# Hybrid layer of memory attention, delta-rule recurrence, forget-gate attention and output projection

A Trainium2 kernel in Tile, and a series of changes to it. Each change is traced through the code, then its result is given.

The kernel streams its weights, `wL` excepted, through `wsplit`, which loads a `raw` tile on the sync queue and splits it into a high part `wh` on the scalar engine and a low part `wl` on the vector engine; TensorE then accumulates three products per contraction tile in a `pj` bank, or in a `bg` bank for `lora`. `mem_phase` splits the memory and the input into high and low tiles and computes memory attention, and `mix_phase` runs six groups of the recurrence and of the forget-gate attention. Each gated output of 128 rows goes by `put_y` to one slice of eight DRAM tiles `ydram`, except the last pair's, which is kept in `self.last`. `split_y` reads the slices back, splits them into `yh` and `yl`, and `out_phase` projects, normalises and adds the residual. Tracked reads and writes order the engines and DMAs, and a tile waits for a free slot of its tag, while weight loads are given a priority offset of 2000, or 0 in the first `wN` projection.

## The inputs

The reference program's inputs, by name, type and shape:

~~~text
x: float32 [1, 256, 4096]
mem: float32 [1, 256, 4096]
g_pre: float32 [1, 4096]
w_in: float32 [1, 4096, 14616]
mu_rwkv: float32 [1, 4864]
w0: float32 [1, 1536]
w_decay_up: float32 [1, 128, 1536]
a0: float32 [1, 1536]
w_iclr_up: float32 [1, 128, 1536]
k_k: float32 [1, 1536]
k_a: float32 [1, 1536]
r_k: float32 [1, 24, 64]
ln_x_w: float32 [1, 1536]
ln_x_b: float32 [1, 1536]
b_f: float32 [1, 24]
g_mem: float32 [1, 4096]
w_mem_kv: float32 [1, 4096, 2048]
w_out: float32 [1, 4096, 4096]
g_post: float32 [1, 4096]
~~~

## The kernel

This version passes the check below.

~~~python
from contextlib import ExitStack
import numpy as np
import concourse.bass as bass
import concourse.tile as tile
from concourse import mybir
F32 = mybir.dt.float32
F32R = mybir.dt.float32r
AF = mybir.ActivationFunctionType
ALU = mybir.AluOpType
AX = mybir.AxisListType
PSUM = bass.MemoryType.PSUM
P = 128
T = 256
D = 4096
KT = D // P
HD = 64
NH = 24
NPAIR = NH // 2
WID = NH * HD
CH = 64
NCH = T // CH
RMS_EPS = 1e-6
GN_EPS = 64e-5
DECAY_C = float(np.exp(-0.5))
NEG = -3.0e38
O_R, O_K, O_V, O_WL, O_AL = 0, 1536, 3072, 4608, 4736
O_GR, O_FQ, O_FK, O_FV, O_FL, O_GF, O_MQ, O_GM = (
    4864, 6400, 7936, 9472, 11008, 11032, 12568, 13592)
def _tiles_order():
    t = [("mem", 128 * i) for i in range(8)]
    for h in range(4):
        t += [("in", O_MQ + 256 * h + 128 * j) for j in range(2)]
        t += [("in", O_GM + 256 * h + 128 * j) for j in range(2)]
    t += [("in", O_WL), ("in", O_AL)]
    for g in range(6):
        for o in (O_R, O_K, O_V, O_GR):
            t += [("in", o + 256 * g + 128 * j) for j in range(2)]
        for p in (2 * g, 2 * g + 1):
            t += [("in", o + 128 * p) for o in (O_FQ, O_FK, O_GF)]
    return t
W_TILES = _tiles_order()
W_INDEX = {k: i for i, k in enumerate(W_TILES)}
Y_ORDER = list(range(24, 32)) + list(range(0, 24))
C_ID, C_MASK, C_CAUS, C_BLK, C_TRI, C_X0, C_ONE, C_SEL, C_END = 0, 128, 256, 384, 512, 640, 896, 1024, 1048
def _constants():
    c = np.zeros((P, C_END), np.float32)
    i = np.arange(P)
    c[:, C_ID:C_ID + P] = np.eye(P)
    s, t = (i % CH)[:, None], np.arange(CH)[None, :]
    c[:, C_MASK:C_MASK + CH] = s < t
    c[:, C_MASK + CH:C_MASK + 2 * CH] = s <= t
    c[:, C_CAUS:C_CAUS + P] = np.where(i[None, :] <= i[:, None], 0.0, NEG)
    c[:, C_BLK:C_BLK + P] = (i[:, None] // HD) == (i[None, :] // HD)
    c[:, C_TRI:C_TRI + P] = i[:, None] <= i[None, :]
    dup = (i % 32) // 8
    x0 = np.zeros((P, 32, 8), np.float32)
    for d in range(4):
        for k in range(8):
            x0[dup == d, d * 8 + k, k] = 1.0
    c[:, C_X0:C_X0 + 256] = x0.reshape(P, 256)
    c[:, C_ONE:C_ONE + P] = 1.0
    for k in range(NH):
        c[k, C_SEL + k] = c[NH + k, C_SEL + k] = 1.0
    return c
_PCOLS = [("g_pre", 32), ("g_mem", 32), ("mu_rwkv", 38), ("w0", 12), ("a0", 12), ("k_k", 12),
          ("k_a", 12), ("r_k", 12), ("ln_x_w", 12), ("ln_x_b", 12)]
P_OFF = {}
_o = 0
for _n, _w in _PCOLS:
    P_OFF[_n] = _o
    _o += _w
P_END = _o
def pack(inputs):
    f = {k: np.ascontiguousarray(v) for k, v in inputs.items()}
    w_in = f["w_in"].reshape(D, -1)
    w_mem = f["w_mem_kv"].reshape(D, -1)
    w_out = f["w_out"].reshape(D, D)
    x = f["x"].reshape(T, D)
    mem = f["mem"].reshape(T, D)
    wT = np.empty((len(W_TILES), P, KT, P), np.float32)
    for i, (src, off) in enumerate(W_TILES):
        w = w_in if src == "in" else w_mem
        wT[i] = w[:, off:off + P].reshape(KT, P, P).transpose(1, 0, 2)
    wN = np.empty((2, P, KT, 512), np.float32)
    for i in range(2):
        wN[i] = w_mem[:, 1024 + 512 * i:1536 + 512 * i].reshape(KT, P, 512).transpose(1, 0, 2)
    wV = np.empty((6, P, KT, 256), np.float32)
    for i in range(6):
        wV[i] = w_in[:, O_FV + 256 * i:O_FV + 256 * i + 256].reshape(KT, P, 256).transpose(1, 0, 2)
    wO = np.empty((8, P, KT, 512), np.float32)
    wo = w_out.reshape(KT, P, D)[Y_ORDER]
    for i in range(8):
        wO[i] = wo[:, :, 512 * i:512 * i + 512].transpose(1, 0, 2)
    wL = np.ascontiguousarray(w_in[:, O_FL:O_FL + NH].reshape(KT, P, NH).transpose(1, 0, 2))
    lora = np.stack([f["w_decay_up"].reshape(P, 6, 256), f["w_iclr_up"].reshape(P, 6, 256)], axis=2)
    par = np.concatenate([f[n].reshape(w, P).T for n, w in _PCOLS], axis=1)
    return {
        "x": x, "mem": mem,
        "xT": np.ascontiguousarray(x.T.reshape(KT, P, T).transpose(1, 0, 2)),
        "memT": np.ascontiguousarray(mem.T.reshape(KT, P, T).transpose(1, 0, 2)),
        "wT": wT, "wN": wN, "wV": wV, "wO": wO, "wL": wL,
        "lora": np.ascontiguousarray(lora),
        "par": np.ascontiguousarray(par),
        "b_f": f["b_f"].reshape(1, NH),
        "g_post": f["g_post"].reshape(1, D),
        "cst": _constants(),
    }
def f32(ap):
    return ap.bitcast(F32)
class Layer:
    def __init__(self, tc, a, ctx, dbg=None):
        self.tc, self.nc, self.a, self.dbg = tc, tc.nc, a, dbg or {}
        pool = lambda **k: ctx.enter_context(tc.tile_pool(**k))
        self.cp = pool(name="cp", bufs=1)
        self.wp = pool(name="wp", bufs=3)
        self.p4 = pool(name="p4", bufs=16)
        dr = pool(name="dr", bufs=1, space=bass.MemoryType.DRAM)
        self.ydram = [dr.tile([P, 4, T], F32, name=f"yd{i}") for i in range(8)]
        self.ncum = dr.tile([NH, T], F32, name="ncum")
        self.pj = pool(name="pj", bufs=4, space=PSUM)
        self.bg = pool(name="bg", bufs=4, space=PSUM)
    def slot(self, name, dt=F32):
        return self.p4.tile([P, 4, T], dt, tag="p4", name=name)
    def psb(self, name):
        return self.bg.tile([P, 512], F32, tag="bg", name=name)
    def setup(self):
        nc, cp = self.nc, self.cp
        self.cst = cp.tile([P, C_END], F32, name="cst")
        self.par = cp.tile([P, P_END], F32, name="par")
        self.eps = cp.tile([P, 2], F32, name="eps")
        nc.vector.memset(self.eps[:, 0:1], RMS_EPS)
        nc.vector.memset(self.eps[:, 1:2], GN_EPS)
        self.ident = self.cst[:, C_ID:C_ID + P]
        self.blk = self.cst[:, C_BLK:C_BLK + P]
        self.ones = self.cst[:, C_ONE:C_ONE + P]
    def prm(self, name, i, rows=slice(0, P)):
        o = P_OFF[name] + i
        return self.par[rows, o:o + 1]
    def wsplit(self, src, shape, name):
        nc = self.nc
        raw = self.wp.tile(shape, F32, tag="raw", name=f"raw{name}", bufs=4)
        nc.sync.dma_start(raw, src)
        wh = self.wp.tile(shape, F32R, tag="wh", name=f"wh{name}")
        wl = self.wp.tile(shape, F32R, tag="wl", name=f"wl{name}")
        nc.scalar.activation(wh, raw, AF.Copy)
        nc.vector.tensor_tensor(wl, raw, f32(wh), ALU.subtract)
        return wh, wl
    def proj_t(self, key, xs, name):
        nc = self.nc
        i = W_INDEX[key]
        ps = self.pj.tile([P, 512], F32, tag="pj", name=f"pj{name}")
        o = ps[:, 0:T]
        for j in range(4):
            with self.tc.high_priority(offset=self.ahead):
                wh, wl = self.wsplit(self.a["wT"][i, :, 8 * j:8 * j + 8, :], [P, 8, P], f"{name}_{j}")
            for k in range(8):
                kt = 8 * j + k
                xh, xl = (s[kt // 4][:, kt % 4, :] for s in xs)
                nc.tensor.matmul(o, wh[:, k, :], xh, start=(kt == 0), stop=False)
                nc.tensor.matmul(o, wh[:, k, :], xl, start=False, stop=False)
                nc.tensor.matmul(o, wl[:, k, :], xh, start=False, stop=(kt == KT - 1))
        return o
    def proj_n(self, src, xs, name, pre=None):
        nc = self.nc
        nco = src.shape[2]
        kc = 1024 // nco
        ps = [self.pj.tile([P, 512], F32, tag="pj", name=f"pn{name}_{t}")[:, 0:nco] for t in range(2)]
        for j in range(KT // kc):
            if pre:
                pre(kc * j)
            with self.tc.high_priority(offset=self.ahead):
                wh, wl = self.wsplit(src[:, kc * j:kc * j + kc, :], [P, kc, nco], f"n{name}_{j}")
            for k in range(kc):
                kt = kc * j + k
                for t in range(2):
                    xh, xl = (s[kt // 4][:, kt % 4, P * t:P * t + P] for s in xs)
                    nc.tensor.matmul(ps[t], xh, wh[:, k, :], start=(kt == 0), stop=False)
                    nc.tensor.matmul(ps[t], xh, wl[:, k, :], start=False, stop=False)
                    nc.tensor.matmul(ps[t], xl, wh[:, k, :], start=False, stop=(kt == KT - 1))
        return ps
    def rstd_of(self, src, pool, name):
        nc = self.nc
        ss = self.cp.tile([P, 2, 4], F32, name=f"ss{name}")
        for t in range(2):
            for q in range(4):
                st = pool.tile([P, 1024], F32, tag="xraw", name=f"nat{name}{t}{q}", bufs=3)
                nc.sync.dma_start(st, src[P * t:P * t + P, 1024 * q:1024 * q + 1024])
                nc.scalar.activation(st, st, AF.Square, accum_out=ss[:, t, q:q + 1])
        r = self.cp.tile([P, 2], F32, name=f"r{name}")
        nc.vector.tensor_reduce(r, ss, AX.X, ALU.add)
        nc.scalar.activation(r, r, AF.Sqrt, bias=self.eps[:, 0:1], scale=1.0 / D)
        nc.vector.reciprocal(r, r)
        dg = pool.tile([P, T], F32, tag="dg", name=f"dg{name}", bufs=1)
        for t in range(2):
            nc.vector.tensor_scalar(dg[:, P * t:P * t + P], self.ident, r[:, t:t + 1], None, ALU.mult)
        ps = self.psb(f"rb{name}")
        nc.tensor.matmul(ps[:, 0:T], self.ones, dg, start=True, stop=True)
        rb = pool.tile([P, T], F32, tag="rb", name=f"rb{name}", bufs=2)
        nc.scalar.activation(rb, ps[:, 0:T], AF.Copy)
        return r, rb
    def put_y(self, kt, y, g, pool):
        yt = pool.tile([P, T], F32, tag="yt", name=f"yt{kt}", bufs=2)
        self.nc.vector.tensor_tensor(yt, y, g, ALU.mult)
        self.nc.sync.dma_start(self.ydram[kt // 4][:, kt % 4, :], yt)
    def mem_phase(self):
        nc, tc, a = self.nc, self.tc, self.a
        with tc.tile_pool(name="pm", bufs=2) as pm:
            mh = [self.slot(f"mh{i}", F32R) for i in range(8)]
            ml = [pm.tile([P, 4, T], F32R, tag="ml", name=f"ml{i}", bufs=8) for i in range(8)]
            def split(i, src, g, h, l, rb):
                raw = pm.tile([P, 4, T], F32, tag="xraw", name=f"{g}raw{i}", bufs=3)
                nc.sync.dma_start(raw, src[:, 4 * i:4 * i + 4, :])
                for k in range(4):
                    sc = self.prm(g, 4 * i + k)
                    if rb is None:
                        nc.scalar.activation(h[:, k, :], raw[:, k, :], AF.Copy, scale=sc)
                        nc.vector.scalar_tensor_tensor(l[:, k, :], raw[:, k, :], sc, f32(h[:, k, :]),
                                                       ALU.mult, ALU.subtract)
                    else:
                        nc.vector.scalar_tensor_tensor(raw[:, k, :], raw[:, k, :], sc, rb,
                                                       ALU.mult, ALU.mult)
                        nc.scalar.activation(h[:, k, :], raw[:, k, :], AF.Copy)
                        nc.vector.tensor_tensor(l[:, k, :], raw[:, k, :], f32(h[:, k, :]), ALU.subtract)
            ms = (mh, ml)
            nc.sync.dma_start(self.par, a["par"])
            mk = [pm.tile([P, 4, T], F32, name=f"mk{i}", bufs=1) for i in range(2)]
            mv = [pm.tile([P, 4, T], F32, name=f"mv{i}", bufs=1) for i in range(2)]
            ahead, self.ahead = self.ahead, 0
            for i in range(2):
                pre = (lambda kt: kt % 4 == 0 and split(kt // 4, a["memT"], "g_mem", mh[kt // 4], ml[kt // 4], None)
                       ) if i == 0 else None
                ps = self.proj_n(a["wN"][i], ms, f"mv{i}", pre)
                if i == 0:
                    nc.sync.dma_start(self.cst, a["cst"])
                    rm, rmb = self.rstd_of(a["mem"], pm, "m")
                    self.ahead = ahead
                for t in range(2):
                    o = mv[t].rearrange("p a b -> p (a b)")[:, 512 * i:512 * i + 512]
                    nc.scalar.activation(o, ps[t], AF.Copy, scale=rm[:, t:t + 1])
            rx, rxb = self.rstd_of(a["x"], pm, "x")
            xh, xl = [], []
            self.xs = (xh, xl)
            def x_piece(i):
                xh.append(self.slot(f"xh{i}", F32R))
                xl.append(self.slot(f"xl{i}", F32R))
                split(i, a["xT"], "g_pre", xh[i], xl[i], rxb)
            for i in range(8):
                ps = self.proj_t(("mem", 128 * i), ms, f"mk{i}")
                nc.vector.tensor_tensor(mk[i // 4][:, i % 4, :], ps, rmb, ALU.mult)
                if i % 2 == 1:
                    x_piece(i // 2)
            for i in range(4, 8):
                x_piece(i)
            self.cum = self.forget_gates(pm)
            for h in range(4):
                q = pm.tile([P, 2, T], F32, tag="q", name=f"mq{h}", bufs=2)
                g = pm.tile([P, 2, T], F32, tag="g", name=f"mg{h}", bufs=2)
                for j in range(2):
                    ps = self.proj_t(("in", O_MQ + 256 * h + 128 * j), self.xs, f"mq{h}{j}")
                    nc.scalar.activation(q[:, j, :], ps, AF.Copy, scale=1.0 / 16.0)
                for j in range(2):
                    ps = self.proj_t(("in", O_GM + 256 * h + 128 * j), self.xs, f"gm{h}{j}")
                    nc.scalar.activation(g[:, j, :], ps, AF.Silu)
                sp = self.psb(f"ms{h}")
                sv = sp.rearrange("p (t m) -> p t m", t=2)
                for t in range(2):
                    for j in range(2):
                        c = 2 * h + j
                        nc.tensor.matmul(sv[:, t, :], q[:, j, P * t:P * t + P], mk[c // 4][:, c % 4, :],
                                         start=(j == 0), stop=(j == 1))
                nm = pm.tile([P, 2], F32, tag="nm", name=f"nm{h}")
                nc.vector.tensor_reduce(nm, sv, AX.X, ALU.max, negate=True)
                pr = pm.tile([P, 2, T], F32, tag="pr", name=f"pr{h}", bufs=1)
                sm = pm.tile([P, 2], F32, tag="sm", name=f"sm{h}")
                for t in range(2):
                    nc.scalar.activation(pr[:, t, :], sv[:, t, :], AF.Exp, bias=nm[:, t:t + 1],
                                         accum_out=sm[:, t:t + 1])
                nc.vector.reciprocal(sm, sm)
                for t in range(2):
                    nc.vector.tensor_scalar(pr[:, t, :], pr[:, t, :], sm[:, t:t + 1], None, ALU.mult)
                tp = self.psb(f"mt{h}")
                tv = tp.rearrange("p (m t) -> p m t", m=2)
                for t in range(2):
                    for m in range(2):
                        nc.tensor.transpose(tv[:, m, P * t:P * t + P], pr[:, t, P * m:P * m + P], self.ident)
                pt = pm.tile([P, 2, T], F32, tag="pt", name=f"pt{h}", bufs=1)
                nc.scalar.activation(pt, tv, AF.Copy)
                op = self.psb(f"mo{h}")
                ov = op.rearrange("p (d t) -> p d t", d=2)
                for d in range(2):
                    for m in range(2):
                        c = 256 * h + 128 * d
                        nc.tensor.matmul(ov[:, d, :], mv[m].rearrange("p a b -> p (a b)")[:, c:c + P],
                                         pt[:, m, :], start=(m == 0), stop=(m == 1))
                for d in range(2):
                    self.put_y(2 * h + d, ov[:, d, :], g[:, d, :], pm)
    def shift_mix(self, ps, mu, out, pr, name):
        nc = self.nc
        pt = pr.tile([P, T + 1], F32, tag="pt", name=f"pt{name}", bufs=2)
        nc.gpsimd.memset(pt[:, 0:1], 0.0)
        nc.scalar.activation(pt[:, 1:T + 1], ps, AF.Copy)
        df = pr.tile([P, T], F32, tag="e", name=f"df{name}", bufs=10)
        nc.vector.tensor_tensor(df, pt[:, 0:T], pt[:, 1:T + 1], ALU.subtract)
        nc.vector.scalar_tensor_tensor(out, df, self.prm("mu_rwkv", mu), pt[:, 1:T + 1], ALU.mult, ALU.add)
    def mix_phase(self):
        nc, tc, a = self.nc, self.tc, self.a
        EV, OD = slice(0, HD), slice(HD, P)
        with tc.tile_pool(name="pr", bufs=1) as pr:
            lr = []
            for n, off, mu in (("wl", O_WL, 36), ("al", O_AL, 37)):
                t = pr.tile([P, T], F32, tag="e", name=n, bufs=10)
                self.shift_mix(self.proj_t(("in", off), self.xs, n), mu, t, pr, n)
                if n == "wl":
                    nc.scalar.activation(t, t, AF.Tanh)
                h = pr.tile([P, T], F32R, name=f"{n}h")
                l = pr.tile([P, T], F32R, name=f"{n}l")
                nc.scalar.activation(h, t, AF.Copy)
                nc.vector.tensor_tensor(l, t, f32(h), ALU.subtract)
                lr.append((h, l))
            with tc.tile_pool(name="pf", bufs=1) as pf:
                for g in range(6):
                    self.rwkv_group(g, lr, pr)
                    self.fox_group(g, pf)
                self.split_y(pf)
    def rwkv_group(self, g, lr, pr):
        nc, tc, a = self.nc, self.tc, self.a
        EV, OD = slice(0, HD), slice(HD, P)
        half = (EV, OD)
        N = f"r{g}"
        def e(name, shape=(P, T)):
            return pr.tile(list(shape), F32, tag="e", name=f"{name}{N}", bufs=10)
        def c4(ap):
            return ap.rearrange("p (c t) -> p c t", c=NCH)
        Tt = [pr.tile([P, 2, NCH, 2, CH], F32, name=f"T{e_}{N}", tag=f"T{e_}") for e_ in range(2)]
        NG = pr.tile([P, 2, NCH, 2, CH], F32, name=f"NG{N}", tag="NG")
        PC = pr.tile([P, 2, NCH], F32, name=f"PC{N}", tag="PC", bufs=2)
        BKn = pr.tile([P, NCH, 2, 2, HD], F32, name=f"BKn{N}", tag="BKn")
        gt = pr.tile([P, 2, T], F32, name=f"gt{N}", tag="gt")
        mask = self.cst[:, C_MASK:C_MASK + P].rearrange("p (u t) -> p u t", u=2)
        Vp, bv = [], []
        with tc.high_priority(offset=self.ahead):
            lh, ll = self.wsplit(a["lora"][:, g], [P, 2, 256], f"lo{N}")
        for p in range(2):
            kp = 2 * g + p
            n = f"{N}{p}"
            kps = self.proj_t(("in", O_K + 128 * kp), self.xs, f"k{n}")
            k = e(f"k{p}")
            self.shift_mix(kps, 12 + kp, k, pr, f"k{n}")
            sq = e(f"sq{p}")
            nc.scalar.activation(sq, k, AF.Square, scale=self.prm("k_k", kp))
            ss = self.psb(f"ss{n}")[:, 0:T]
            nc.tensor.matmul(ss, self.blk, sq, start=True, stop=True)
            rn = e(f"rn{p}")
            nc.vector.tensor_scalar(rn, ss, 1e-24, None, ALU.max)
            nc.scalar.activation(rn, rn, AF.Sqrt)
            nc.vector.reciprocal(rn, rn)
            kk = e(f"kk{p}")
            nc.vector.scalar_tensor_tensor(kk, k, self.prm("k_k", kp), rn, ALU.mult, ALU.mult)
            lps = self.psb(f"lp{n}")
            for u in range(2):
                o = lps[:, T * u:T * u + T]
                h, l = lr[u]
                cs = slice(128 * p, 128 * p + 128)
                nc.tensor.matmul(o, lh[:, u, cs], h, start=True, stop=False)
                nc.tensor.matmul(o, lh[:, u, cs], l, start=False, stop=False)
                nc.tensor.matmul(o, ll[:, u, cs], h, start=False, stop=True)
            La = pr.tile([P, NCH, 96], F32, name=f"La{n}", tag="La")
            Lb = pr.tile([P, NCH, 96], F32, name=f"Lb{n}", tag="Lb")
            nc.gpsimd.memset(La[:, :, 0:32], 0.0)
            nc.gpsimd.memset(Lb[:, :, 0:32], 0.0)
            nc.scalar.activation(La[:, :, 32:96], c4(lps[:, 0:T]), AF.Sigmoid, bias=self.prm("w0", kp))
            al = e(f"al{p}")
            nc.scalar.activation(al, lps[:, T:2 * T], AF.Sigmoid, bias=self.prm("a0", kp))
            s, d = La, Lb
            for i in range(6):
                w = 1 << i
                nc.vector.tensor_tensor(d[:, :, 32:96], s[:, :, 32:96], s[:, :, 32 - w:96 - w], ALU.add)
                s, d = d, s
            Pw = pr.tile([P, NCH, CH + 1], F32, name=f"Pw{n}", tag="Pw", bufs=2)
            Pi = e(f"Pi{p}")
            nc.scalar.activation(Pw, s[:, :, 31:96], AF.Exp, scale=-DECAY_C)
            nc.scalar.activation(c4(Pi), s[:, :, 32:96], AF.Exp, scale=DECAY_C)
            nc.gpsimd.tensor_copy(PC[:, p, :], Pw[:, :, CH])
            for u, hf in enumerate(half):
                nc.vector.scalar_tensor_tensor(Tt[u][hf, p, :, 0, :], c4(kk)[hf], -1.0, Pw[hf, :, 0:CH],
                                               ALU.mult, ALU.mult)
            BK = pr.tile([P, NCH, 3, CH], F32, name=f"BK{n}", tag="BK", bufs=2)
            nc.vector.tensor_tensor(kk, kk, al, ALU.mult)
            nc.vector.tensor_tensor(BK[:, :, 1, :], c4(kk), c4(Pi), ALU.mult)
            nc.vector.tensor_scalar(al, al, -1.0, self.prm("k_a", kp), ALU.add, ALU.mult)
            km = e(f"km{p}")
            nc.vector.scalar_tensor_tensor(km, al, 1.0, k, ALU.add, ALU.mult)
            nc.vector.tensor_tensor(BK[EV, :, 2, :], c4(km)[EV], c4(Pi)[EV], ALU.mult)
            nc.vector.tensor_tensor(BK[OD, :, 0, :], c4(km)[OD], c4(Pi)[OD], ALU.mult)
            rps = self.proj_t(("in", O_R + 128 * kp), self.xs, f"r{n}")
            r = e(f"r{p}")
            self.shift_mix(rps, kp, r, pr, f"r{n}")
            for u, hf in enumerate(half):
                nc.vector.tensor_tensor(Tt[u][hf, p, :, 1, :], c4(r)[hf], Pw[hf, :, 1:CH + 1], ALU.mult)
            nc.vector.scalar_tensor_tensor(r, r, self.prm("r_k", kp), km, ALU.mult, ALU.mult)
            for u, hf in enumerate(half):
                sl = slice(1, 3) if u == 0 else slice(0, 2)
                gp = self.psb(f"gp{n}{u}").rearrange("p (c k t) -> p c k t", c=NCH, k=2)
                for c in range(NCH):
                    nc.tensor.matmul(gp[:, c], BK[hf, c, sl, :], Tt[u][hf, p, c], start=True, stop=True)
                of = half[1 - u]
                mb = lambda rows: mask[rows].unsqueeze(1).to_broadcast([HD, NCH, 2, CH])
                nc.vector.tensor_tensor(NG[hf, p], gp[hf], mb(hf), ALU.mult)
                nc.vector.tensor_tensor(Tt[u][of, p], gp[of], mb(of), ALU.mult)
            for u, hf in enumerate(half):
                sl = slice(1, 3) if u == 0 else slice(0, 2)
                bt = self.psb(f"bt{n}{u}")[:, 0:T].rearrange("p (c j) -> p c j", c=NCH)
                for c in range(NCH):
                    nc.tensor.transpose(bt[:, c], BK[hf, c, sl, :], self.ident[hf, hf])
                nc.scalar.activation(BKn[:, :, p, u, :], bt, AF.Copy)
            vps = self.proj_t(("in", O_V + 128 * kp), self.xs, f"v{n}")
            vp = pr.tile([P, T + 2 * CH], F32, name=f"vp{n}", tag="vp", bufs=3)
            nc.gpsimd.memset(vp[:, 0:CH], 0.0)
            nc.gpsimd.memset(vp[:, CH + T:], 0.0)
            v = vp[:, CH:CH + T]
            self.shift_mix(vps, 24 + kp, v, pr, f"v{n}")
            Vp.append(vp)
            bs = self.psb(f"bs{n}")[:, 0:T]
            nc.tensor.matmul(bs, self.blk, r, start=True, stop=True)
            b = pr.tile([P, T], F32, name=f"bv{n}", tag="bv", bufs=3)
            nc.vector.tensor_tensor(b, bs, v, ALU.mult)
            bv.append(b)
        for p in range(2):
            gps = self.proj_t(("in", O_GR + 128 * (2 * g + p)), self.xs, f"g{N}{p}")
            nc.scalar.activation(gt[:, p, :], gps, AF.Silu)
        ng = NG.rearrange("p a c k t -> p (a c) k t")
        for q in (32, 96):
            nc.vector.tensor_copy(ng[q:q + 32, :, 0, 0:32], ng[q:q + 32, :, 0, 32:64])
        NN = pr.tile([P, 32, 32], F32, name=f"NN{N}", tag="NN")
        src = ng[:, :, 0, 0:32].rearrange("p u t -> p t u").unsqueeze(2).to_broadcast([P, 32, 4, 8])
        nc.vector.transpose(NN, src)
        nc.vector.memset(NN.rearrange("p t s -> p (t s)")[:, ::33], 1.0)
        X = pr.tile([P, 32, 8], F32, name=f"X{N}", tag="X")
        nc.gpsimd.tensor_copy(X, self.cst[:, C_X0:C_X0 + 256].rearrange("p (i c) -> p i c", c=8))
        xt = X.rearrange("p i c -> p c i")
        for i in range(1, 32):
            tm = pr.tile([P, 8, 32], F32, name=f"tm{N}{i}", tag="tm")
            nc.vector.tensor_tensor(tm[:, :, 0:i + 1], NN[:, i, 0:i + 1].unsqueeze(1).to_broadcast([P, 8, i + 1]),
                                    xt[:, :, 0:i + 1], ALU.mult)
            nc.vector.tensor_reduce(X[:, i, :], tm[:, :, 0:i + 1], AX.X, ALU.add)
        En = pr.tile([P, 8, 32], F32, name=f"En{N}", tag="En")
        nc.vector.transpose(En.rearrange("p u (d c) -> p c d u", d=4), xt)
        Et = pr.tile([P, 8, CH], F32, name=f"Et{N}", tag="Et")
        for q in range(4):
            rows = slice(32 * q, 32 * q + 32)
            o = 32 * (q % 2)
            nc.vector.transpose(Et[rows, :, o:o + 32], En[rows])
            if q % 2:
                nc.gpsimd.memset(Et[rows, :, 0:32], 0.0)
        zp = self.psb(f"zp{N}")[:, 0:256].rearrange("p (u c) -> p u c", u=8)
        for u in range(8):
            for o in (0, 64):
                nc.tensor.matmul(zp[o + 32:o + 64, u, :], ng[o:o + 32, u, 0, 32:64], En[o:o + 32, u, :],
                                 start=True, stop=True)
        Z = pr.tile([P, 8, 32], F32, name=f"Z{N}", tag="Z")
        for o in (32, 96):
            nc.scalar.activation(Z[o:o + 32], zp[o:o + 32], AF.Copy)
        ep = self.psb(f"ep{N}")[:, 0:256].rearrange("p (u c) -> p u c", u=8)
        for u in range(8):
            for o in (0, 64):
                nc.tensor.matmul(ep[o:o + 32, u, :], Z[o + 32:o + 64, u, :], Et[o + 32:o + 64, u, 32:64],
                                 start=True, stop=True)
        for o in (0, 64):
            nc.scalar.activation(Et[o:o + 32, :, 32:64], ep[o:o + 32], AF.Copy)
        Y = pr.tile([P, 2, T], F32, name=f"Y{N}", tag="Y")
        S = pr.tile([P, 2, HD], F32, name=f"S{N}_0", tag="S", bufs=2)
        nc.gpsimd.memset(S, 0.0)
        SU = pr.tile([P, 2, 2, 2, HD], F32, name=f"SU{N}_0", tag="SU", bufs=2)
        for u, hf in enumerate(half):
            nc.gpsimd.memset(SU[hf, :, u, 0, :], 0.0)
        for c in range(NCH):
            for u, hf in enumerate(half):
                of = half[1 - u]
                tv = self.psb(f"tv{N}{c}{u}")[:, 0:P].rearrange("p (a i) -> p a i", a=2)
                for p in range(2):
                    o = CH * (c + u)
                    nc.tensor.transpose(tv[:, p], Vp[p][hf, o:o + P], self.ident[hf, hf])
                nc.scalar.activation(SU[of, :, u, :, :], tv[of].unsqueeze(2).to_broadcast([HD, 2, 2, HD]), AF.Copy)
            rp = self.psb(f"rp{N}{c}")[:, 0:P].rearrange("p (a i) -> p a i", a=2)
            for p in range(2):
                for u, hf in enumerate(half):
                    nc.tensor.matmul(rp[hf, p, :], Tt[u][:, p, c, 0, :], SU[:, p, u, 0, :], start=True, stop=True)
            R = pr.tile([P, 2, HD], F32, name=f"R{N}{c}", tag="R", bufs=2)
            nc.vector.tensor_copy(R, rp)
            up = self.psb(f"up{N}{c}")[:, 0:P].rearrange("p (a i) -> p a i", a=2)
            for p in range(2):
                for u, hf in enumerate(half):
                    nc.tensor.matmul(up[hf, p, :], Et[hf, 4 * p + c, :], R[hf, p, :], start=True, stop=True)
            nc.vector.tensor_copy(SU[EV, :, 0, 1, :], up[EV])
            nc.scalar.activation(SU[OD, :, 1, 1, :], up[OD], AF.Copy)
            if c < NCH - 1:
                sp = self.psb(f"sp{N}{c}")[:, 0:P].rearrange("p (a i) -> p a i", a=2)
                for p in range(2):
                    for u, hf in enumerate(half):
                        nc.tensor.matmul(sp[hf, p, :], BKn[:, c, p, u, :], SU[:, p, u, 1, :], start=True, stop=True)
                nc.vector.tensor_tensor(S, S, sp, ALU.add)
                Sn = pr.tile([P, 2, HD], F32, name=f"S{N}_{c + 1}", tag="S", bufs=2)
                SUn = pr.tile([P, 2, 2, 2, HD], F32, name=f"SU{N}_{c + 1}", tag="SU", bufs=2)
                nc.vector.tensor_tensor(Sn, S, PC[:, :, c:c + 1].to_broadcast([P, 2, HD]), ALU.mult)
                for u, hf in enumerate(half):
                    nc.scalar.activation(SUn[hf, :, u, 0, :], Sn[hf], AF.Copy)
            yp = self.psb(f"yp{N}{c}")[:, 0:P].rearrange("p (a t) -> p a t", a=2)
            for p in range(2):
                for u, hf in enumerate(half):
                    nc.tensor.matmul(yp[hf, p, :], SU[:, p, u, 0, :], Tt[u][:, p, c, 1, :], start=True, stop=False)
                    nc.tensor.matmul(yp[hf, p, :], SU[hf, p, u, 1, :], NG[hf, p, c, 1, :], start=False, stop=True)
            nc.scalar.activation(Y[:, :, CH * c:CH * c + CH], yp, AF.Copy)
            if c < NCH - 1:
                S, SU = Sn, SUn
        for p in range(2):
            kp = 2 * g + p
            n = f"{N}{p}"
            mp = self.psb(f"mp{n}")[:, 0:T]
            nc.tensor.matmul(mp, self.blk, Y[:, p, :], start=True, stop=True)
            yc = e(f"yc{p}")
            nc.vector.scalar_tensor_tensor(yc, mp, -1.0 / HD, Y[:, p, :], ALU.mult, ALU.add)
            sq = e(f"ysq{p}")
            nc.scalar.activation(sq, yc, AF.Square)
            vp = self.psb(f"vv{n}")[:, 0:T]
            nc.tensor.matmul(vp, self.blk, sq, start=True, stop=True)
            sd = e(f"sd{p}")
            nc.scalar.activation(sd, vp, AF.Sqrt, bias=self.eps[:, 1:2], scale=1.0 / HD)
            nc.vector.reciprocal(sd, sd)
            nc.vector.tensor_tensor(yc, yc, sd, ALU.mult)
            nc.vector.tensor_scalar(yc, yc, self.prm("ln_x_w", kp), self.prm("ln_x_b", kp), ALU.mult, ALU.add)
            nc.vector.tensor_tensor(yc, yc, bv[p], ALU.add)
            self.put_y(8 + kp, yc, gt[:, p, :], pr)
    def forget_gates(self, pf):
        nc, a = self.nc, self.a
        with self.tc.high_priority(offset=self.ahead):
            raw = self.wp.tile([P, KT, NH], F32, tag="raw", name="rawfl", bufs=4)
            nc.sync.dma_start(raw, a["wL"])
            w = pf.tile([P, KT, 2, NH], F32R, name="wfl")
            nc.scalar.activation(w[:, :, 0, :], raw, AF.Copy)
            nc.vector.tensor_tensor(w[:, :, 1, :], raw, f32(w[:, :, 0, :]), ALU.subtract)
        bf = pf.tile([P, NH], F32, name="bf")
        nc.sync.dma_start(bf, a["b_f"].to_broadcast([P, NH]))
        ps = self.pj.tile([P, 512], F32, tag="pj", name="pjfl")[0:2 * NH, 0:T]
        for k in range(KT):
            xh, xl = (s[k // 4][:, k % 4, :] for s in self.xs)
            lw = w[:, k].rearrange("p a h -> p (a h)")
            nc.tensor.matmul(ps, lw, xh, start=(k == 0), stop=False)
            nc.tensor.matmul(ps, lw, xl, start=False, stop=(k == KT - 1))
        zz = pf.tile([2 * NH, T], F32, name="zz")
        nc.scalar.activation(zz, ps, AF.Copy)
        zp = self.psb("zfl")[:, 0:2 * NH].rearrange("p (t h) -> p t h", t=2)
        for t in range(2):
            nc.tensor.matmul(zp[:, t, :], zz[:, P * t:P * t + P], self.cst[0:2 * NH, C_SEL:C_SEL + NH],
                             start=True, stop=True)
        def sm(name):
            return pf.tile([P, 2, NH], F32, name=f"fl{name}")
        z, az, u, ln, t1, lf = (sm(n) for n in ("z", "az", "u", "ln", "t1", "lf"))
        nc.vector.tensor_tensor(z, zp, bf.unsqueeze(1).to_broadcast([P, 2, NH]), ALU.add)
        nc.vector.scalar_tensor_tensor(az, z, -1.0, z, ALU.mult, ALU.max)
        nc.scalar.activation(az, az, AF.Exp, scale=-1.0)
        nc.vector.tensor_scalar(u, az, 1.0, None, ALU.add)
        nc.scalar.activation(ln, u, AF.Ln)
        nc.vector.tensor_scalar(t1, u, -1.0, None, ALU.add)
        nc.vector.tensor_tensor(t1, az, t1, ALU.subtract)
        nc.vector.reciprocal(u, u)
        nc.vector.tensor_tensor(t1, t1, u, ALU.mult)
        nc.vector.tensor_tensor(ln, ln, t1, ALU.add)
        nc.vector.scalar_tensor_tensor(lf, z, 0.0, ln, ALU.min, ALU.subtract)
        tri = self.cst[:, C_TRI:C_TRI + P]
        cp = self.psb("cum")[:, 0:2 * NH].rearrange("p (t h) -> p t h", t=2)
        nc.tensor.matmul(cp[:, 0, :], tri, lf[:, 0, :], start=True, stop=True)
        nc.tensor.matmul(cp[:, 1, :], self.ones, lf[:, 0, :], start=True, stop=False)
        nc.tensor.matmul(cp[:, 1, :], tri, lf[:, 1, :], start=False, stop=True)
        cum = self.cp.tile([P, 2, NH], F32, name="cum")
        nc.vector.tensor_copy(cum, cp)
        tp = self.psb("cumt")[0:NH, 0:T]
        for t in range(2):
            nc.tensor.transpose(tp[:, P * t:P * t + P], cum[:, t, :], self.ident)
        nt = pf.tile([NH, T], F32, name="ncum")
        nc.scalar.activation(nt, tp, AF.Copy, scale=-1.0)
        nc.sync.dma_start(self.ncum, nt)
        return cum
    def fox_group(self, g, pf):
        nc, a, cum = self.nc, self.a, self.cum
        caus = self.cst[:, C_CAUS:C_CAUS + P]
        vn = pf.tile([P, 2, 256], F32, tag="vn", name=f"vn{g}", bufs=2)
        ps = self.proj_n(a["wV"][g], self.xs, f"fv{g}")
        for t in range(2):
            nc.scalar.activation(vn[:, t, :], ps[t], AF.Copy)
        for kp in (2 * g, 2 * g + 1):
            n = f"f{kp}"
            nq = pf.tile([P, 2, T], F32, tag="nq", name=f"nq{n}", bufs=2)
            nc.sync.dma_start(nq, self.ncum[2 * kp:2 * kp + 2, :].unsqueeze(0).to_broadcast([P, 2, T]))
            qk = []
            for off, sc in ((O_FQ, 0.125), (O_FK, 1.0)):
                ps = self.proj_t(("in", off + P * kp), self.xs, f"q{off}{n}")
                t = pf.tile([P, T], F32, tag=f"q{off}", name=f"q{off}{n}", bufs=2)
                nc.scalar.activation(t, ps, AF.Copy, scale=sc)
                qk.append(t)
            q, k = qk
            gt = pf.tile([P, T], F32, tag="gt", name=f"g{n}", bufs=2)
            nc.scalar.activation(gt, self.proj_t(("in", O_GF + P * kp), self.xs, f"g{n}"), AF.Silu)
            L = pf.tile([P, 2, 3, P], F32, tag="L", name=f"L{n}", bufs=2)
            Lf = L.rearrange("p u b s -> p u (b s)")
            for u in range(2):
                hf = slice(HD * u, HD * u + HD)
                h = 2 * kp + u
                sp = self.psb(f"s{n}{u}")[:, 0:384]
                nc.tensor.matmul(sp[:, 0:P], q[hf, 0:P], k[hf, 0:P], start=True, stop=True)
                nc.tensor.matmul(sp[:, P:384], q[hf, P:T], k[hf, :], start=True, stop=True)
                nc.vector.scalar_tensor_tensor(Lf[:, u, 0:P], sp[:, 0:P], cum[:, 0, h:h + 1], nq[:, u, 0:P],
                                               ALU.add, ALU.add)
                nc.vector.scalar_tensor_tensor(Lf[:, u, P:384], sp[:, P:384], cum[:, 1, h:h + 1], nq[:, u, :],
                                               ALU.add, ALU.add)
            dg = L[:, :, ::2, :]
            nc.vector.tensor_tensor(dg, dg, caus.unsqueeze(1).unsqueeze(1).to_broadcast([P, 2, 2, P]), ALU.add)
            mx = pf.tile([P, 2, 2], F32, tag="mx", name=f"mx{n}", bufs=2)
            sm = pf.tile([P, 2, 2], F32, tag="sm", name=f"sm{n}", bufs=2)
            spans = (slice(0, P), slice(P, 384))
            for t, sl in enumerate(spans):
                nc.vector.tensor_reduce(mx[:, t, :], Lf[:, :, sl], AX.X, ALU.max, negate=True)
            for u in range(2):
                for t, sl in enumerate(spans):
                    nc.scalar.activation(Lf[:, u, sl], Lf[:, u, sl], AF.Exp, bias=mx[:, t, u:u + 1],
                                         accum_out=sm[:, t, u:u + 1])
            nc.vector.reciprocal(sm, sm)
            op = self.psb(f"o{n}")[:, 0:T]
            for u in range(2):
                hf = slice(HD * u, HD * u + HD)
                for t, sl in enumerate(spans):
                    nc.vector.tensor_scalar(Lf[:, u, sl], Lf[:, u, sl], sm[:, t, u:u + 1], None, ALU.mult)
                tp = self.psb(f"t{n}{u}")[:, 0:384]
                for b in range(3):
                    nc.tensor.transpose(tp[:, P * b:P * b + P], L[:, u, b, :], self.ident)
                pt = pf.tile([P, 384], F32, tag="pt", name=f"pt{n}{u}", bufs=2)
                nc.scalar.activation(pt, tp, AF.Copy)
                c = 128 * (kp % 2) + HD * u
                nc.tensor.matmul(op[hf, :], vn[:, 0, c:c + HD], pt[:, 0:T], start=True, stop=False)
                nc.tensor.matmul(op[hf, P:T], vn[:, 1, c:c + HD], pt[:, T:384], start=False, stop=True)
            if kp < NPAIR - 1:
                self.put_y(20 + kp, op, gt, pf)
            else:
                self.last = (op, gt)
    def split_y(self, pool):
        nc = self.nc
        self.yh, self.yl = [], []
        for i in range(8):
            n = 3 if i == 7 else 4
            if n == 4:
                y = self.slot(f"y{i}")
            else:
                y = pool.tile([P, 2, 3, P], F32, tag="L", name=f"y{i}", bufs=2)
                y = y.rearrange("p u b s -> p (u b s)").rearrange("p (k t) -> p k t", t=T)
            nc.sync.dma_start(y, self.ydram[i][:, 0:n, :])
            h, l = self.slot(f"yh{i}", F32R), self.slot(f"yl{i}", F32R)
            for k in range(4):
                if k < n:
                    yk = y[:, k, :]
                else:
                    yk = pool.tile([P, T], F32, tag="yt", name="ytlast", bufs=2)
                    nc.vector.tensor_tensor(yk, *self.last, ALU.mult)
                nc.scalar.activation(h[:, k, :], yk, AF.Copy)
                nc.vector.tensor_tensor(l[:, k, :], yk, f32(h[:, k, :]), ALU.subtract)
            self.yh.append(h)
            self.yl.append(l)
    def out_phase(self):
        nc, tc, a = self.nc, self.tc, self.a
        with tc.tile_pool(name="po", bufs=2) as po:
            yg, ss = [], po.tile([P, 2, 8], F32, name="oss", bufs=1)
            xr = [po.tile([P, 2, 512], F32, tag="xr", name=f"xr{i}", bufs=8) for i in range(8)]
            for i in range(8):
                gp = po.tile([P, 512], F32, tag="gp", name=f"gp{i}")
                nc.sync.dma_start(gp, a["g_post"][:, 512 * i:512 * i + 512].to_broadcast([P, 512]))
                ps = self.proj_n(a["wO"][i], (self.yh, self.yl), f"o{i}")
                nc.sync.dma_start(xr[i], a["x"].rearrange("(t p) d -> p t d", p=P)[:, :, 512 * i:512 * i + 512])
                yt = po.tile([P, 2, 512], F32, tag="yg", name=f"yg{i}", bufs=8)
                yg.append(yt)
                for t in range(2):
                    sq = po.tile([P, 512], F32, tag="sq", name=f"sq{i}{t}", bufs=1)
                    nc.scalar.activation(sq, ps[t], AF.Square, accum_out=ss[:, t, i:i + 1])
                    nc.vector.tensor_tensor(yt[:, t, :], ps[t], gp, ALU.mult)
            r = po.tile([P, 2], F32, name="orr", bufs=1)
            nc.vector.tensor_reduce(r, ss, AX.X, ALU.add)
            nc.scalar.activation(r, r, AF.Sqrt, bias=self.eps[:, 0:1], scale=1.0 / D)
            nc.vector.reciprocal(r, r)
            out = a["out"].rearrange("(t p) d -> p t d", p=P)
            for i in range(8):
                for t in range(2):
                    nc.vector.scalar_tensor_tensor(xr[i][:, t, :], yg[i][:, t, :], r[:, t:t + 1],
                                                   xr[i][:, t, :], ALU.mult, ALU.add)
                nc.sync.dma_start(out[:, :, 512 * i:512 * i + 512], xr[i])
def hybrid_layer(tc, a, parts="mrfo", dbg=None):
    with ExitStack() as ctx:
        l = Layer(tc, a, ctx, dbg)
        l.ahead = 2000
        l.setup()
        l.mem_phase()
        l.mix_phase()
        if "d" in parts:
            for i, (h, lo) in enumerate(zip(l.yh, l.yl)):
                tc.nc.sync.dma_start(a["dy"][0, i], f32(h).rearrange("p a b -> p (a b)"))
                tc.nc.sync.dma_start(a["dy"][1, i], f32(lo).rearrange("p a b -> p (a b)"))
        if "o" in parts:
            l.out_phase()
_INS = ["x", "mem", "xT", "memT", "wT", "wN", "wV", "wO", "wL", "lora", "par", "b_f", "g_post", "cst"]
def kernel(**inputs):
    import concourse.bacc as bacc
    from concourse.bass_utils import run_bass_kernel_spmd
    nc = bacc.Bacc("TRN2", target_bir_lowering=False, num_devices=1)
    packed = pack({k: np.asarray(v) for k, v in inputs.items()})
    arrays, a = {}, {}
    for n in _INS:
        arrays[f"in_{n}"] = packed[n]
        a[n] = nc.dram_tensor(f"in_{n}", packed[n].shape, F32, kind="ExternalInput").ap()
    a["out"] = nc.dram_tensor("out_0", (T, D), F32, kind="ExternalOutput").ap()
    with tile.TileContext(nc, schedule_with_timeline_sim=True) as tc:
        hybrid_layer(tc, a)
    r = run_bass_kernel_spmd(nc, [arrays], core_ids=[0])
    return r.results[0]["out_0"].reshape(1, T, D)
~~~

## The check

Each version is built for the chip and then run in the instruction-level simulator with its race detector on. The run must end, and the outputs must be finite and agree with the reference within bounds. A version can fail by a data race (a PSUM bank conflict among them), a semaphore race, a deadlock, NaN or inf, wrong values, a read of memory that it has not written, or a refusal by the build. The simulator fills memory that was never written with NaN and refuses most reads of bytes that still belong to an earlier tile. Tile gives a tile its slot at its first write; tiles of one tag take their slots in the order in which the code first writes them, while other ready work may be reordered; a deadlock over slots is found when the kernel is built.

## Change 1, to the kernel above

~~~diff
--- before.py
+++ after.py
@@ -221,19 +221,16 @@
                                                        ALU.mult, ALU.mult)
                         nc.scalar.activation(h[:, k, :], raw[:, k, :], AF.Copy)
                         nc.vector.tensor_tensor(l[:, k, :], raw[:, k, :], f32(h[:, k, :]), ALU.subtract)
+            nc.sync.dma_start(self.par, a["par"])
+            for i in range(8):
+                split(i, a["memT"], "g_mem", mh[i], ml[i], None)
+            nc.sync.dma_start(self.cst, a["cst"])
             ms = (mh, ml)
-            nc.sync.dma_start(self.par, a["par"])
+            rm, rmb = self.rstd_of(a["mem"], pm, "m")
             mk = [pm.tile([P, 4, T], F32, name=f"mk{i}", bufs=1) for i in range(2)]
             mv = [pm.tile([P, 4, T], F32, name=f"mv{i}", bufs=1) for i in range(2)]
-            ahead, self.ahead = self.ahead, 0
             for i in range(2):
-                pre = (lambda kt: kt % 4 == 0 and split(kt // 4, a["memT"], "g_mem", mh[kt // 4], ml[kt // 4], None)
-                       ) if i == 0 else None
-                ps = self.proj_n(a["wN"][i], ms, f"mv{i}", pre)
-                if i == 0:
-                    nc.sync.dma_start(self.cst, a["cst"])
-                    rm, rmb = self.rstd_of(a["mem"], pm, "m")
-                    self.ahead = ahead
+                ps = self.proj_n(a["wN"][i], ms, f"mv{i}")
                 for t in range(2):
                     o = mv[t].rearrange("p a b -> p (a b)")[:, 512 * i:512 * i + 512]
                     nc.scalar.activation(o, ps[t], AF.Copy, scale=rm[:, t:t + 1])
~~~

All eight `memT` splits, the `cst` load and the `mem` `rstd_of` now precede the `wN` projections, whose weight loads use `self.ahead` throughout rather than 0 at first. Two things are to be checked: whether the prioritised `raw`, `wh` and `wl` tiles can never hold up the `memT` loads that fill `mh` and `ml`, and whether splits and `rstd_of` can share the three `xraw` slots in code order.

`raw`, `wh` and `wl` belong to `self.wp`. A `memT` load goes to tag `xraw` of `pm` and is split, using `self.par`, into `mh[i]` and `ml[i]`. The eight `mh` tiles take 8 of 16 `p4` slots and the eight `ml` tiles have 8 slots, so no split waits for a slot that a weight holds. With priority, three `wh` and `wl` pairs can be filled early. The fourth waits for the matmuls of chunk 0, which read `mh[0]` and `ml[0]`; their chain contains no `wp` tile, so it advances.

`xraw` has 3 slots, and the code first writes eight `memT` tiles, then eight `nat` tiles. A `memT` tile is free after four `AF.Copy` and four `scalar_tensor_tensor` reads, a `nat` tile after its in-place `AF.Square`, whose sum goes to `ss` in `cp`. None of these needs a later `xraw` tile, so the slots rotate.

The `cst` load precedes `rstd_of`, which reads `self.ident` and `self.ones`. Eight tiles of four slices cover all 32 `kt` of the projections, and `pre` stays None.

Verdict: it passes the check.

Result: the version passed the check.

## Change 2, to the kernel above

~~~diff
--- before.py
+++ after.py
@@ -713,7 +713,7 @@
         arrays[f"in_{n}"] = packed[n]
         a[n] = nc.dram_tensor(f"in_{n}", packed[n].shape, F32, kind="ExternalInput").ap()
     a["out"] = nc.dram_tensor("out_0", (T, D), F32, kind="ExternalOutput").ap()
-    with tile.TileContext(nc, schedule_with_timeline_sim=True) as tc:
+    with tile.TileContext(nc) as tc:
         hybrid_layer(tc, a)
     r = run_bass_kernel_spmd(nc, [arrays], core_ids=[0])
     return r.results[0]["out_0"].reshape(1, T, D)
~~~

The `TileContext` is opened without `schedule_with_timeline_sim=True`, so instructions are ordered by the default scheduler while the kernel body stays the same. Two things are to be checked: whether the `raw`, `wh`, `wl` and `pj` slots can all be granted in the new order without a circular wait, and whether `split_y` still finds slots in `p4`, `L` and `yt` while `self.last` is held.

In code order a `raw` tile is read only by the two instructions that split it, and a `wh` and `wl` pair, once split, only by the matmuls after it. Code order thus needs one live `raw` of 4, at most two `wh` and two `wl` of 3, as the `lora` pair stays live over the projections up to its matmuls for `p` 1, and at most two `pj` tiles of 4, in `proj_n`. First writes within a tag keep code order under either scheduler. The earliest instruction not yet issued has all earlier ones behind it, and no later tile of its tag has taken its slot, so a slot comes free and no circle closes.

In `p4`, eight `mh` and eight `xh` and `xl` tiles make 16 until the last `mem` projection, then 16 `xh` and `xl` until the last `O_GF` one. In `split_y`, `i = 6` needs 12 + 1 + 2 = 15 slots and `i = 7` needs 14 + 2 = 16, because that `y` comes from `L`. `L` and `yt` have 2 slots each, freed by the transposes and by the stores to `ydram`. `self.last` holds a `bg` bank and a `gt` slot, tags that nothing later requests.

Verdict: it passes the check.

Result: the version passed the check.

## Change 3, on top of change 1

~~~diff
--- before.py
+++ after.py
@@ -160,14 +160,12 @@
                 nc.tensor.matmul(o, wh[:, k, :], xl, start=False, stop=False)
                 nc.tensor.matmul(o, wl[:, k, :], xh, start=False, stop=(kt == KT - 1))
         return o
-    def proj_n(self, src, xs, name, pre=None):
+    def proj_n(self, src, xs, name):
         nc = self.nc
         nco = src.shape[2]
         kc = 1024 // nco
         ps = [self.pj.tile([P, 512], F32, tag="pj", name=f"pn{name}_{t}")[:, 0:nco] for t in range(2)]
         for j in range(KT // kc):
-            if pre:
-                pre(kc * j)
             with self.tc.high_priority(offset=self.ahead):
                 wh, wl = self.wsplit(src[:, kc * j:kc * j + kc, :], [P, kc, nco], f"n{name}_{j}")
             for k in range(kc):
@@ -318,7 +316,6 @@
                 for g in range(6):
                     self.rwkv_group(g, lr, pr)
                     self.fox_group(g, pf)
-                self.split_y(pf)
     def rwkv_group(self, g, lr, pr):
         nc, tc, a = self.nc, self.tc, self.a
         EV, OD = slice(0, HD), slice(HD, P)
@@ -634,30 +631,17 @@
                 c = 128 * (kp % 2) + HD * u
                 nc.tensor.matmul(op[hf, :], vn[:, 0, c:c + HD], pt[:, 0:T], start=True, stop=False)
                 nc.tensor.matmul(op[hf, P:T], vn[:, 1, c:c + HD], pt[:, T:384], start=False, stop=True)
-            if kp < NPAIR - 1:
-                self.put_y(20 + kp, op, gt, pf)
-            else:
-                self.last = (op, gt)
-    def split_y(self, pool):
+            self.put_y(20 + kp, op, gt, pf)
+    def split_y(self):
         nc = self.nc
         self.yh, self.yl = [], []
         for i in range(8):
-            n = 3 if i == 7 else 4
-            if n == 4:
-                y = self.slot(f"y{i}")
-            else:
-                y = pool.tile([P, 2, 3, P], F32, tag="L", name=f"y{i}", bufs=2)
-                y = y.rearrange("p u b s -> p (u b s)").rearrange("p (k t) -> p k t", t=T)
-            nc.sync.dma_start(y, self.ydram[i][:, 0:n, :])
+            y = self.wp.tile([P, 4, T], F32, tag="raw", name=f"y{i}", bufs=4)
+            nc.sync.dma_start(y, self.ydram[i])
             h, l = self.slot(f"yh{i}", F32R), self.slot(f"yl{i}", F32R)
             for k in range(4):
-                if k < n:
-                    yk = y[:, k, :]
-                else:
-                    yk = pool.tile([P, T], F32, tag="yt", name="ytlast", bufs=2)
-                    nc.vector.tensor_tensor(yk, *self.last, ALU.mult)
-                nc.scalar.activation(h[:, k, :], yk, AF.Copy)
-                nc.vector.tensor_tensor(l[:, k, :], yk, f32(h[:, k, :]), ALU.subtract)
+                nc.scalar.activation(h[:, k, :], y[:, k, :], AF.Copy)
+                nc.vector.tensor_tensor(l[:, k, :], y[:, k, :], f32(h[:, k, :]), ALU.subtract)
             self.yh.append(h)
             self.yl.append(l)
     def out_phase(self):
@@ -693,6 +677,7 @@
         l.setup()
         l.mem_phase()
         l.mix_phase()
+        l.split_y()
         if "d" in parts:
             for i, (h, lo) in enumerate(zip(l.yh, l.yl)):
                 tc.nc.sync.dma_start(a["dy"][0, i], f32(h).rearrange("p a b -> p (a b)"))
@@ -710,7 +695,7 @@
         arrays[f"in_{n}"] = packed[n]
         a[n] = nc.dram_tensor(f"in_{n}", packed[n].shape, F32, kind="ExternalInput").ap()
     a["out"] = nc.dram_tensor("out_0", (T, D), F32, kind="ExternalOutput").ap()
-    with tile.TileContext(nc, schedule_with_timeline_sim=True) as tc:
+    with tile.TileContext(nc) as tc:
         hybrid_layer(tc, a)
     r = run_bass_kernel_spmd(nc, [arrays], core_ids=[0])
     return r.results[0]["out_0"].reshape(1, T, D)
~~~

`proj_n` loses `pre`, the last pair goes through `put_y`, `split_y` runs after the `mix_phase` pools close with its inputs in `raw`, and the timeline scheduling flag goes. Two things are to be checked: whether the `y` tiles get `raw` slots without waiting on prioritised `wO` tiles that need `yh` and `yl`, and whether every `ydram` slice is stored before `split_y` loads it.

The code writes tag `raw` in this order: the chunks of the last `O_GF` projection, the eight `y` tiles, then the `wO` chunks. `high_priority` moves ready work, but first writes within a tag keep code order, so no `wO` chunk takes a slot before the eighth `y` has one. A `y` tile is freed by four `AF.Copy` and four subtracts into `yh` and `yl`. These need 8 + 8 = 16 `p4` slots, which is `bufs=16`, and the 16 `xh` and `xl` tiles there end with that `O_GF` projection. Nothing in the chain reads `wO`, so it drains under the default scheduler as well.

`put_y` is called with `2 * h + d` for slices 0 to 7, `8 + kp` for 8 to 19, and `20 + kp` for 20 to 31, now with `kp` 11 included: 32 slices, four in each `ydram` tile. The Trainium skill, "DMA: Bandwidth & Descriptors", says that a shared queue does not order a load after a store. The tracked dependence on the `ydram` tile makes each load wait for its four stores.

Verdict: it passes the check.

Result: the version passed the check.

## Change 4, to the kernel above

~~~diff
--- before.py
+++ after.py
@@ -645,22 +645,12 @@
         nc = self.nc
         self.yh, self.yl = [], []
         for i in range(8):
-            n = 3 if i == 7 else 4
-            if n == 4:
-                y = self.slot(f"y{i}")
-            else:
-                y = pool.tile([P, 2, 3, P], F32, tag="L", name=f"y{i}", bufs=2)
-                y = y.rearrange("p u b s -> p (u b s)").rearrange("p (k t) -> p k t", t=T)
-            nc.sync.dma_start(y, self.ydram[i][:, 0:n, :])
+            y = self.wp.tile([P, 4, T], F32, tag="raw", name=f"y{i}", bufs=4)
+            nc.sync.dma_start(y, self.ydram[i])
             h, l = self.slot(f"yh{i}", F32R), self.slot(f"yl{i}", F32R)
             for k in range(4):
-                if k < n:
-                    yk = y[:, k, :]
-                else:
-                    yk = pool.tile([P, T], F32, tag="yt", name="ytlast", bufs=2)
-                    nc.vector.tensor_tensor(yk, *self.last, ALU.mult)
-                nc.scalar.activation(h[:, k, :], yk, AF.Copy)
-                nc.vector.tensor_tensor(l[:, k, :], yk, f32(h[:, k, :]), ALU.subtract)
+                nc.scalar.activation(h[:, k, :], y[:, k, :], AF.Copy)
+                nc.vector.tensor_tensor(l[:, k, :], y[:, k, :], f32(h[:, k, :]), ALU.subtract)
             self.yh.append(h)
             self.yl.append(l)
     def out_phase(self):
~~~

`split_y` now loads each whole `ydram[i]` into a `raw` tile of `wp` and splits all four slices from it, with no separate path for the last product. Two things are to be checked: whether `put_y` has written every slice of `ydram[7]` that is loaded, given the `self.last` branch in `fox_group`, and whether `y` tiles and prioritised `wO` tiles can share `raw` without a circular wait.

`fox_group` calls `self.put_y(20 + kp, op, gt, pf)` only under `if kp < NPAIR - 1`, so for `kp` 0 to 10, slices 20 to 30. For `kp` 11 it only keeps `self.last = (op, gt)`. `mem_phase` writes slices 0 to 7 and `rwkv_group` 8 to 19. `ydram[7]` covers slices 28 to 31 and so receives its first three; no line stores the fourth.

At `i = 7` the new `nc.sync.dma_start(y, self.ydram[i])` reads all four. One slice of 128 partitions by 256 columns, a quarter of the tile, is memory never written and so NaN in the simulator. A chip would be harmed too: it would load stale bytes in place of the last product, which no line now computes, since nothing reads `self.last`.

The `raw` tag closes no circle. The eight `y` tiles are first written ahead of every `wO` chunk, and are freed by splits into `yh` and `yl`, which need 16 `p4` slots and no `wO` weight. The order reaches the load of `ydram[7]`, and the NaN enters there.

Verdict: it produces NaN or inf.

Result: the version produced NaN or inf.

~~~text
NonfiniteError: yd7_73 has 32768 nan elements, 25%
~~~

## Change 5, to the kernel above

~~~diff
--- before.py
+++ after.py
@@ -646,17 +646,12 @@
         self.yh, self.yl = [], []
         for i in range(8):
             n = 3 if i == 7 else 4
-            if n == 4:
-                y = self.slot(f"y{i}")
-            else:
-                y = pool.tile([P, 2, 3, P], F32, tag="L", name=f"y{i}", bufs=2)
-                y = y.rearrange("p u b s -> p (u b s)").rearrange("p (k t) -> p k t", t=T)
-            nc.sync.dma_start(y, self.ydram[i][:, 0:n, :])
+            y = self.slot(f"y{i}")
+            nc.sync.dma_start(y[:, 0:n, :], self.ydram[i][:, 0:n, :])
             h, l = self.slot(f"yh{i}", F32R), self.slot(f"yl{i}", F32R)
             for k in range(4):
-                if k < n:
-                    yk = y[:, k, :]
-                else:
+                yk = y[:, k, :]
+                if k >= n:
                     yk = pool.tile([P, T], F32, tag="yt", name="ytlast", bufs=2)
                     nc.vector.tensor_tensor(yk, *self.last, ALU.mult)
                 nc.scalar.activation(h[:, k, :], yk, AF.Copy)
~~~

`split_y` takes the eighth `y` tile from `p4` like the others instead of from tag `L`, loading three slices and still computing the fourth from `self.last`. Two things are to be checked: whether the 16 `p4` slots suffice for `y7`, `yh7` and `yl7` alongside the earlier `yh` and `yl` tiles, and whether the slice of `y7` that the DMA leaves unwritten is never read.

When `i` reaches 7, `p4` holds the `yh` and `yl` tiles of seven earlier passes, 14 of its 16 slots. The eighth `y` takes the fifteenth at its DMA, and the eighth `yh` the sixteenth at its first `AF.Copy`. The eighth `yl` is first written by the subtract at `k = 0`, which needs a seventeenth.

That `y` is released only after its subtracts for `k` 0, 1 and 2, and all three write the `yl` that has no slot. The other holders are released only after their own last matmuls, in the last `wO` projection. Already for `wO[0]`, `kc` is 2, and chunks 14 and 15, `kt` 28 to 31, read the missing `yl`. So `yl` waits for `y` or an earlier pair, `y` waits for `yl`, and the pairs wait for matmuls that wait for `yl`. Behind them, weights of those chunks hold `wh` slots and unfinished projections hold both `gp` slots.

The DMA writes `y[:, 0:n, :]` with `n` 3. At `k = 3`, `yk = y[:, k, :]` only forms a view, which `ytlast` replaces, so the unwritten slice is never read. The slots alone make the build stop.

Verdict: it deadlocks.

Result: the version deadlocked.

~~~text
DeadlockException: Deadlock detected!
Tile gp2_20786 (needed by I-20787, InstDMACopy from kernel.py::668) is waiting for a slot of tag 'gp' of pool 'po' (bufs=2); all of that tag's slots are held by gp0_20186, gp1_20486.
Tile yl7_20161 (needed by I-20171, InstTensorTensor from kernel.py::658) is waiting for a slot of tag 'p4' of pool 'p4' (bufs=16); all of that tag's slots are held by y7_20158, yh0_20076, yh1_20088, yh2_20100, yh3_20112, yh4_20124, yh5_20136, yh6_20148, yh7_20160, yl0_20077, yl1_20089, yl2_20101, yl3_20113, yl4_20125, yl5_20137, yl6_20149.
Tile whno1_15_20762 (needed by I-20764, InstActivation from kernel.py::145) is waiting for a slot of tag 'wh' of pool 'wp' (bufs=3); all of that tag's slots are held by whno0_14_20444, whno0_15_20462, whno1_14_20744.
[cut]
~~~

## Change 6, on top of change 3

~~~diff
--- before.py
+++ after.py
@@ -160,7 +160,7 @@
                 nc.tensor.matmul(o, wh[:, k, :], xl, start=False, stop=False)
                 nc.tensor.matmul(o, wl[:, k, :], xh, start=False, stop=(kt == KT - 1))
         return o
-    def proj_n(self, src, xs, name):
+    def proj_n(self, src, xs, name, pre=None):
         nc = self.nc
         nco = src.shape[2]
         kc = 1024 // nco
@@ -695,7 +695,7 @@
         arrays[f"in_{n}"] = packed[n]
         a[n] = nc.dram_tensor(f"in_{n}", packed[n].shape, F32, kind="ExternalInput").ap()
     a["out"] = nc.dram_tensor("out_0", (T, D), F32, kind="ExternalOutput").ap()
-    with tile.TileContext(nc) as tc:
+    with tile.TileContext(nc, schedule_with_timeline_sim=True) as tc:
         hybrid_layer(tc, a)
     r = run_bass_kernel_spmd(nc, [arrays], core_ids=[0])
     return r.results[0]["out_0"].reshape(1, T, D)
~~~

`proj_n` gains a parameter `pre=None` that its body does not use, and the `TileContext` is opened with `schedule_with_timeline_sim=True`. Two things are to be checked: whether the `raw` slots shared by the `y` tiles of `split_y` and the prioritised `wO` loads are granted without a circular wait in the new order, and whether no caller of `proj_n` depends on `pre` being called.

`split_y` stands between `l.mix_phase()` and `l.out_phase()`, so on tag `raw` the code writes the last `O_GF` chunks, the eight `y` tiles, then the `wO` chunks. A priority offset of 2000 or another scheduler reorders ready work, not the first writes of one tag. The `O_GF` chunks leave `raw` once split, and their matmuls read `wh`, `wl`, `xh` and `xl`. A `y` tile needs its four `put_y` stores, then is freed by four `AF.Copy` and four subtracts. Their targets are 8 `yh` and 8 `yl` tiles, 16 in the 16 slots of `p4`, which the `xh` and `xl` tiles have left after that projection. No step waits for `wO`, so no circle forms.

`proj_n` has three call sites: `a["wN"][i], ms, f"mv{i}"`, then `a["wV"][g], self.xs, f"fv{g}"`, then `a["wO"][i], (self.yh, self.yl), f"o{i}"`. Each binds `src`, `xs` and `name` and leaves `pre` at None. The eight calls `split(i, a["memT"], "g_mem", mh[i], ml[i], None)` already stand ahead of the first `proj_n`, so `mh` and `ml` are written without a callback.

Verdict: it passes the check.

Result: the version passed the check.
